# A change to a kernel

A Trainium2 kernel in Tile for eight cores. Each change is traced through the code before it is run; then its result is given, and at the end why.

## The inputs

From the reference program:

~~~python
D_MODEL = 1024
BATCH = 1
SEQ = 512
DEPTH = 2
HEAD_DIM = 64
ROPE_THETA = 10000.0
EPS = 1e-6
NEG = -1e30
D_FF = 4 * D_MODEL
N_MEM = 256
MEM_HEADS = 4
NSA_HEADS = 12
NSA_KV_HEADS = 3
NSA_GQA = NSA_HEADS // NSA_KV_HEADS
CMP_BLOCK = 32
CMP_STRIDE = 16
CMP_HIDDEN = 256
SEL_BLOCK = 64
SEL_TOPK = 16
WINDOW = 512
NSA_Q_BLOCK = 32
SEL_FORCE = 1e9
DIL_PATTERNS = ((128, 1), (512, 4), (2048, 16))
N_DIL_GROUPS = 3
DIL_SLOTS = 8
DIL_Q_BLOCK = 64
N_A_LAYERS = DEPTH // 2
N_B_LAYERS = DEPTH - N_A_LAYERS
MEM_W = MEM_HEADS * HEAD_DIM
A_Q = NSA_HEADS * HEAD_DIM
A_KV = NSA_KV_HEADS * HEAD_DIM
A_GATES = 3 * NSA_HEADS
A_IN = A_Q + 6 * A_KV + MEM_W + A_GATES
A_OUT = A_Q + MEM_W
A_SPLITS = (A_Q, A_Q + A_KV, A_Q + 2 * A_KV, A_Q + 3 * A_KV, A_Q + 4 * A_KV, A_Q + 5 * A_KV, A_Q + 6 * A_KV, A_Q + 6 * A_KV + MEM_W)
B_Q = N_DIL_GROUPS * DIL_SLOTS * HEAD_DIM
B_IN = B_Q + MEM_W
B_OUT = DIL_SLOTS * HEAD_DIM + MEM_W
SHARED_KV = 2 * DIL_SLOTS * HEAD_DIM
~~~

## The kernel

This version passes the check below. Parts that the changes do not touch are left out, as marked.

~~~python
import numpy as np
import concourse.bass as bass
from concourse import mybir
BF = mybir.dt.bfloat16
F32 = mybir.dt.float32
FR = mybir.dt.float32r
I32 = mybir.dt.int32
OP = mybir.AluOpType
AF = mybir.ActivationFunctionType
AX = mybir.AxisListType.X
# ... lines 11 to 16 stand in the diff
        "w_up": (None, None, AXES),
        "w_down": (None, AXES, None),
        "mem": (None, AXES, None),
    }
def _tables():
    half = 32
    inv = 10000.0 ** (-np.arange(half, dtype=np.float32) / half)
    def cs(pos):
        ang = np.asarray(pos, np.float32)[:, None] * inv[None, :]
        c, s = np.cos(ang), np.sin(ang)
# ... lines 27 to 34 stand in the diff
    ropec = np.zeros((8, 12, 128), np.float32)
    rho = np.arange(8) // 2 + 4 * (np.arange(8) % 2)
    keypos = (8 * np.arange(64)[None, :] + rho[:, None]).reshape(-1)
    kp16 = (8 * np.arange(16)[None, :] + rho[:, None]).reshape(-1)
    keyposA = (128 * np.arange(4)[:, None] + kp16[None, :]).reshape(-1)
    n = np.arange(32)
    cend = 16 * n + 31
# ... lines 42 to 49 stand in the diff
            cmk[c, 32 * g:32 * g + 32, g] = np.where(ok[:64].T, 0, NEG)
        flag[c, :, 0] = t >= 31
        ropec[c] = cs(cend[(12 * c + np.arange(12)) % 32])
    s2, jj = np.divmod(np.arange(128), 64)
    bandq = np.zeros((128, 4, 512), np.float32)
    bandk = np.zeros((128, 4, 512), np.float32)
    tq = keypos
    for i in range(4):
        ti = 8 * jj + i + 4 * s2
        d = ti[:, None] - keypos[None, :]
        bandq[:, i] = np.where((d >= 0) & (d <= 128), 0, NEG)
        d = tq[None, :] - ti[:, None]
        bandk[:, i] = np.where((d >= 0) & (d <= 128), 0, NEG)
    t0 = 8 * jj + 4 * s2
    d = t0[:, None] - t0[None, :]
    m1 = np.where(d >= 0, 0, NEG)
# ... lines 66 to 72 stand in the diff
    from contextlib import ExitStack
    with ExitStack() as es:
        cst = es.enter_context(tc.sbuf_pool(name="cst", bufs=1))
        wk = es.enter_context(tc.sbuf_pool(name="wk", bufs=2))
        pp = es.enter_context(tc.psum_pool(name="pp", bufs=8))
        _body(tc, nc, ins, outs, cst, wk, pp)
def _body(tc, nc, ins, outs, cst, wk, pp):
    V, S, G, T, SP = nc.vector, nc.scalar, nc.gpsimd, nc.tensor, nc.sync
    dbg = globals().get("_dbg", lambda *a: None)
# ... lines 82 to 92 stand in the diff
    pid = SP.partition_id()
    rho = SP.snap(pid // 2 + (pid % 2) * 4)
    pidg = G.partition_id()
    rhog = G.snap(pidg // 2 + (pidg % 2) * 4)
    def ps(name="b", dt=F32, n=512):
        return pp.tile([128, n], dt, name=name, tag="b")
    def bc(ap, n):
        p, f = ap.shape
        return ap.unsqueeze(1).to_broadcast([p, n, f])
    def bcl(ap, n):
        return ap.unsqueeze(2).to_broadcast([ap.shape[0], ap.shape[1], n])
    def bcast(dst, src, repeat=None, rearrange=None, sizes=None):
        with tc.collective(replica_groups=GROUPS, shared_outs=[dst], sems=1) as cc:
            (r,) = cc.sems
            inc = cc.remote_dma_broadcast_einops(dst, src, remote_sem=r, repeat=repeat, rearrange=rearrange, sizes=sizes)
            cc.wait_inc(r, inc, acquire=[dst])
    def bcasts(items):
        with tc.collective(replica_groups=GROUPS, shared_outs=[it[0] for it in items], sems=len(items)) as cc:
            incs = [cc.remote_dma_broadcast_einops(d, a, remote_sem=r, **kw) for (d, a, kw), r in zip(items, cc.sems)]
            for (d, a, kw), r, inc in zip(items, cc.sems, incs):
                cc.wait_inc(r, inc, acquire=[d])
# ... lines 114 to 116 left out
    def load(gate, out, in_, depth=3):
        d = SP.dma_start(out=out, in_=in_)
# ... lines 119 to 123 left out
    def dyn(t, i=None):
        return t[bass.ds(pid if i is None else i, 1)].squeeze(0)
    x_r = ins["x"][0].rearrange("(j r) d -> r j d", r=8)
    x2 = cst.tile([128, 1024], BF, name="x2")
    SP.dma_start(out=x2[0:64, :], in_=dyn(x_r, rho))
    idb = cst.tile([128, 128], BF, name="idb")
    S.dma_start(out=idb[:], in_=ident_d[:, :])
# ... lines 131 to 133 left out
    S.dma_start(out=grow[0:16, :], in_=ins["attn_norm"][:, :].rearrange("l (k p) -> (l k) p", p=128))
    S.dma_start(out=grow[16:32, :], in_=ins["mlp_norm"][:, :].rearrange("l (k p) -> (l k) p", p=128))
    S.dma_start(out=grow[32:40, :], in_=ins["kv_norm"][:].rearrange("(k p) -> k p", p=128))
    S.dma_start(out=grow[40:56, :], in_=ins["mem_norm"][:, :].rearrange("l (k p) -> (l k) p", p=128))
    awin = ins["a_w_in"][0].rearrange("(k p) n -> p k n", p=128)
    wkv = cst.tile([128, 8, 1152], BF, name="wkv", tag="W1")
    SP.dma_start(out=wkv[:, 0:2, :], in_=awin[:, 0:2, 768:1920])
    SP.dma_start(out=x2[64:128, :], in_=dyn(x_r, rho))
    for h in range(1, 4):
        SP.dma_start(out=wkv[:, 2 * h:2 * h + 2, :], in_=awin[:, 2 * h:2 * h + 2, 768:1920])
    rope = cst.tile([128, 128], F32, name="rope")
    SP.dma_start(out=rope[:], in_=dyn(dram["rope"]))
# ... lines 146 to 153 left out
    G.dma_start(out=gall[:, 1:4, :], in_=ins["a_k_norm"][0].partition_broadcast(128))
    G.dma_start(out=gall[:, 0, :], in_=ins["a_q_norm"][0].partition_broadcast(128))
    G.dma_start(out=gall[:, 4:6, :], in_=ins["mem_q_norm"][:, :].partition_broadcast(128))
    G.dma_start(out=gall[:, 6:8, :], in_=ins["mem_k_norm"][:, :].partition_broadcast(128))
    wq = cst.tile([128, 8, 1060], BF, name="wq", tag="W2")
    for h in range(2):
        SP.dma_start(out=wq[:, 4 * h:4 * h + 4, 0:768], in_=awin[:, 4 * h:4 * h + 4, 0:768])
        SP.dma_start(out=wq[:, 4 * h:4 * h + 4, 768:1060], in_=awin[:, 4 * h:4 * h + 4, 1920:2212])
    w1r = cst.tile([64, 2, 2, 2, 256], FR, name="w1r", tag="w1r")
# ... lines 163 to 165 left out
    for i in range(2):
        for h in range(2):
            G.dma_start(out=w1r[:, i, h, :, :], in_=w1d[bass.ds(rhog, 1), i, h].squeeze(0).rearrange("a d n -> d a n"))
            SP.dma_start(out=pos[4 * i + 2 * h:4 * i + 2 * h + 2, :], in_=dyn(posd[:, i, h], rho))
    memx = cst.tile([32, 1024], BF, name="memx", tag="xb")
    SP.dma_start(out=memx[:], in_=ins["mem"][0])
    G.dma_start(out=gall[:, 8, :], in_=ins["kv_k_norm"][:].partition_broadcast(128))
    G.dma_start(out=gall[:, 9:12, :], in_=ins["b_q_norm"][0].partition_broadcast(128))
    selb = cst.tile([96, 12], BF, name="selb")
    SP.dma_start(out=selb[:], in_=sel_d[:, :])
    b1 = cst.tile([4, 128], BF, name="b1")
    SP.dma_start(out=b1[:], in_=ins["a_cmp_b1"][0].rearrange("i (h p) -> (i h) p", p=128))
    b2 = cst.tile([12, 2, 64], BF, name="b2")
    SP.dma_start(out=b2[:], in_=ins["a_cmp_b2"][0].partition_broadcast(12))
    w2 = cst.tile([128, 2, 2, 64], BF, name="w2")
    for i in range(2):
# ... lines 182 to 199 stand in the diff
    SP.dma_start(out=cmk[:], in_=dyn(dram["cmk"]))
    wup, wdn = [], []
    wo = cst.tile([128, 8, 1024], BF, name="wo", tag="wo")
    wo_src = ins["a_w_out"][0].rearrange("(c q h d) n -> q d c h n", c=4, q=2, h=2, d=64)
    def load_wo(gate):
        for c in range(4):
            for q in range(2):
                load(gate, wo[64 * q:64 * q + 64, 2 * c:2 * c + 2, :], wo_src[q, :, c])
    def load_mlp(l, gate):
        wup.append(cst.tile([128, 8, 512], BF, name=f"wup{l}", tag="M0"))
        wdn.append(cst.tile([128, 4, 1024], BF, name=f"wdn{l}", tag="M1"))
        wu = ins["w_up"][l].rearrange("(k p) n -> p k n", p=128)
        wd = ins["w_down"][l].rearrange("(k p) n -> p k n", p=128)
# ... lines 213 to 216 left out
    idr = cst.tile([128, 128], FR, name="idr")
    V.tensor_copy(idr[:], idb[:])
    onesb = cst.tile([128, 128], BF, name="onesb")
    V.memset(onesb[:], 1.0)
    hall = cst.tile([128, 3072], FR, name="hall", tag="PT")
# ... lines 222 to 224 left out
    G.memset(hall[0:64, 0:768].bitcast(F32), 0.0)
    sel96 = cst.tile([96, 12], FR, name="sel96")
    V.tensor_copy(sel96[:], selb[:])
    gps = ps("gps", BF)
    T.transpose(gps[:, 0:56], grow[:], idb[0:56, 0:56])
# ... lines 230 to 238 left out
    def mk_tab(a, b, i, rp, p0, p1):
        G.tensor_tensor(out=a[p0:p1], in0=rp[p0:p1, 0:64], in1=gall[p0:p1, i, :], op=OP.mult)
        G.tensor_tensor(out=b[p0:p1, 0:32], in0=rp[p0:p1, 64:96], in1=gall[p0:p1, i, 32:64], op=OP.mult)
        G.tensor_tensor(out=b[p0:p1, 32:64], in0=rp[p0:p1, 96:128], in1=gall[p0:p1, i, 0:32], op=OP.mult)
    kta, ktb, _ = rope_tab("ak1", rope)
    mk_tab(kta, ktb, GV["ak1"], rope, 0, 64)
    mk_tab(kta, ktb, GV["ak2"], rope, 64, 128)
    qta, qtb, _ = rope_tab("aq", rope)
    mk_tab(qta, qtb, GV["aq"], rope, 0, 128)
    cta, ctb, _ = rope_tab("ak0", ropec)
    mk_tab(cta, ctb, GV["ak0"], ropec, 0, 12)
    btab = []
    for nm in ("bq0", "bq1", "bq2", "kk"):
        a, b, _ = rope_tab(nm, rope)
        mk_tab(a, b, GV[nm], rope, 0, 128)
        btab.append((a, b))
    mkg = cst.tile([64, 64], F32, name="mkg")
    G.tensor_copy(mkg[0:32], gall[0:32, GV["mk0"], :])
    G.tensor_copy(mkg[32:64], gall[32:64, GV["mk1"], :])
    mqg = []
    for nm in ("mq0", "mq1"):
        t = cst.tile([128, 64], F32, name="g_" + nm)
        G.tensor_copy(t[:], gall[:, GV[nm], :])
        mqg.append(t)
    def rsqrt(v, p, n):
# ... lines 264 to 266 left out
        V.tensor_scalar(out=t[0:p], in0=v.bitcast(I32), scalar1=1, scalar2=None, op0=OP.logical_shift_right)
        V.tensor_scalar(out=y[0:p].bitcast(I32), in0=t[0:p], scalar1=-1, scalar2=0x5F3759DF, op0=OP.mult, op1=OP.add)
        for _ in range(2):
            V.scalar_tensor_tensor(out=a[0:p], in0=y[0:p], scalar=-0.5, in1=y[0:p], op0=OP.mult, op1=OP.mult)
            V.tensor_tensor(out=a[0:p], in0=a[0:p], in1=v, op=OP.mult)
            V.scalar_tensor_tensor(out=y[0:p], in0=a[0:p], scalar=1.5, in1=y[0:p], op0=OP.add, op1=OP.mult)
        return y
    def norm(U, p, H, epsw):
        sq = wk.tile([128, 512], F32, name="n_sq", bufs=1)
# ... lines 276 to 278 left out
        V.tensor_reduce(out=ss[0:p, 0:H], in_=sqv, axis=AX, op=OP.add)
        v = wk.tile([128, 8], F32, name="n_v")
        V.tensor_scalar(out=v[0:p, 0:H], in0=ss[0:p, 0:H], scalar1=1.0 / 64, scalar2=epsw, op0=OP.mult, op1=OP.add)
        ri = rsqrt(v[0:p, 0:H], p, H)
        un = wk.tile([128, 512], F32, name="n_un", bufs=1)
        unv = un[0:p, 0:H * 64].rearrange("p (h d) -> p h d", d=64)
        V.tensor_tensor(out=unv, in0=U, in1=bcl(ri[0:p, 0:H], 64), op=OP.mult)
        return unv
    def rope_apply(unv, p, H, ta, tbb, outv):
        t1 = wk.tile([128, 512], F32, name="n_t1", bufs=1)
        t1v = t1[0:p, 0:H * 64].rearrange("p (h d) -> p h d", d=64)
        t2 = wk.tile([128, 512], F32, name="n_t2", bufs=1)
        t2v = t2[0:p, 0:H * 64].rearrange("p (h d) -> p h d", d=64)
        G.tensor_tensor(out=t1v, in0=unv, in1=bc(ta, H), op=OP.mult)
        V.tensor_tensor(out=t2v[:, :, 0:32], in0=unv[:, :, 32:64], in1=bc(tbb[:, 0:32], H), op=OP.mult)
        V.tensor_tensor(out=t2v[:, :, 32:64], in0=unv[:, :, 0:32], in1=bc(tbb[:, 32:64], H), op=OP.mult)
        V.tensor_tensor(out=outv, in0=t1v, in1=t2v, op=OP.add)
    def hilo(src, gi, nm, p=128, n=64):
        xg = wk.tile([128, 8, n], F32, name=f"xg{n}", tag="xg", bufs=1)
        hi = wk.tile([128, 8, n], BF, name=f"hi_{nm}", bufs=1)
        lo = wk.tile([128, 8, n], BF, name=f"lo_{nm}", bufs=1)
        V.tensor_tensor(out=xg[:], in0=src, in1=bcl(gcol(gi), n), op=OP.mult)
        S.copy(hi[:], xg[:])
        V.tensor_tensor(out=lo[:], in0=xg[:], in1=hi[:], op=OP.subtract)
        return hi, lo
    xps = ps("xps", BF, 1024)
    for k in range(8):
        T.transpose(xps[:, 64 * k:64 * k + 64], x2[0:64, 128 * k:128 * k + 128], idb[0:64, 0:64])
# ... lines 307 to 309 left out
    S.copy(xT[:], xpv)
    junk = wk.tile([128, 1024], BF, name="junk", tag="yb")
    ssx = cst.tile([128, 1], F32, name="ssx")
    S.activation(junk[:], x2[:], AF.Square, accum_out=ssx[:])
    wx = cst.tile([128, 1], F32, name="wx")
    V.tensor_scalar(out=wx[:], in0=ssx[:], scalar1=1.0 / 1024, scalar2=EPS, op0=OP.mult, op1=OP.add)
    epsw = cst.tile([128, 1], F32, name="epsw")
    V.tensor_scalar(out=epsw[:], in0=wx[:], scalar1=EPS, scalar2=None, op0=OP.mult)
# ... lines 318 to 321 left out
    V.tensor_scalar(out=rxh[:], in0=rx[:], scalar1=0.5, scalar2=None, op0=OP.mult)
    pk = ps("pk")
    pc = ps("pc")
    for k in range(8):
        for t, hl in enumerate((hi, lo)):
            st, sp = (k == 0 and t == 0), (k == 7 and t == 1)
            for b in range(2):
                T.matmul(pk[64 * b:64 * b + 64, 0:384], lhsT=hl[:, k, :], rhs=wkv[:, k, 384 + 384 * b:768 + 384 * b], start=st, stop=sp)
            for b in range(2):
                T.matmul(pc[64 * b:64 * b + 64, 0:192], lhsT=hl[:, k, :], rhs=wkv[:, k, 192 * b:192 * b + 192], start=st, stop=sp)
    w2r = cst.tile([128, 2, 2, 64], FR, name="w2r")
    G.tensor_copy(w2r[:], w2[:])
    cps = ps("cps", BF)
    T.transpose(cps[0:64, 0:8], pos[:], idb[0:8, 0:8])
    T.transpose(cps[:, 8:12], b1[:], idb[0:4, 0:4])
# ... lines 337 to 340 left out
    kvc = cst.tile([128, 3, 64], FR, name="kvc")
    S.activation(kvc[:], pc[:, 0:192].rearrange("p (g d) -> p g d", d=64), AF.Copy, scale=rxa[:])
# ... lines 343 to 347 left out
    for i in range(2):
        for ha in range(4):
            o, x_, sc = kc4v[:, i, ha, :, 0:31], kcv[:, :, i, ha:ha + 61:2], posT[:, 4 * i + ha:4 * i + ha + 1]
            if ha < 2:
                V.tensor_scalar(out=o, in0=x_, scalar1=sc, scalar2=None, op0=OP.add)
# ... lines 353 to 358 left out
    S.copy(hidp[:, 0:256], hp_[0:96, 0:256])
    V.tensor_copy(hidp[:, 256:512], hp_[0:96, 256:512])
    bcast(hidg, hidp, rearrange="R (S c) f -> S (R c) f", sizes={"c": 12})
    vb = cst.tile([128, 3, 66], FR, name="vb")
    V.memset(vb[:].bitcast(F32), 1.0)
    S.activation(vb[:, :, 0:64], pk[:, 192:384].rearrange("p (g d) -> p g d", d=64), AF.Copy, scale=rxa[:])
    Vg = cst.tile([128, 8, 198], FR, name="Vg", tag="Vg")
    kun = norm(pk[:, 0:192].rearrange("p (g d) -> p g d", d=64), 128, 3, epsw[:])
    krp = cst.tile([128, 3, 64], FR, name="krp")
    rope_apply(kun, 128, 3, kta[:], ktb[:], krp[:])
    kps = ps("kps")
    for g in range(3):
# ... lines 371 to 380 stand in the diff
    wqv = wq[:, :, 0:1024].rearrange("p k (h t d) -> p k h t d", t=2, d=64)
    wgv = wq[:, :, 1024:1060].rearrange("p k (h t d) -> p k h t d", t=2, d=3)
    for k in range(8):
        for t, hl in enumerate((hi, lo)):
            st, sp = (k == 0 and t == 0), (k == 7 and t == 1)
            for b in range(2):
                T.matmul(pq[64 * b:64 * b + 64, :], lhsT=hl[:, k, :], rhs=wqv[:, k, :, b, :], start=st, stop=sp)
    for k in range(8):
        for b in range(2):
            T.matmul(pg[64 * b:64 * b + 64, 0:18], lhsT=hi[:, k, :], rhs=wgv[:, k, :, b, :], start=(k == 0), stop=(k == 7))
    pqv = pq[:].rearrange("p (h d) -> p h d", d=64)
    qun = norm(pqv, 128, 8, epsw[:])
# ... lines 393 to 406 stand in the diff
                V.tensor_copy(o, t[0:64, 0:128 * m])
    q_transposes(qrp, qT, 0, 8, None)
    gate = cst.tile([128, 6, 3], F32, name="gate")
# ... lines 410 to 416 stand in the diff
        T.transpose(mps[:, 32 * k:32 * k + 32], memx[:, 128 * k:128 * k + 128], idb[0:32, 0:32])
    mpv = mps[:, 0:256].rearrange("p (k n) -> p k n", k=8)
    mhl = [hilo(mpv, 5 + l, f"m{l}", n=32) for l in range(2)]
    mj = wk.tile([32, 1024], BF, name="mj", tag="yb")
    ssm = wk.tile([128, 1], F32, name="ssm")
    S.activation(mj[:], memx[:], AF.Square, accum_out=ssm[0:32])
    for b in range(1, 4):
        V.tensor_copy(ssm[32 * b:32 * b + 32], ssm[0:32])
    wm = wk.tile([128, 1], F32, name="wm")
    V.tensor_scalar(out=wm[:], in0=ssm[:], scalar1=1.0 / 1024, scalar2=EPS, op0=OP.mult, op1=OP.add)
    epm = wk.tile([128, 1], F32, name="epm")
    V.tensor_scalar(out=epm[:], in0=wm[:], scalar1=EPS, scalar2=None, op0=OP.mult)
# ... lines 429 to 434 left out
                    o = 64 * kv + 32 * l
                    T.matmul(pm[o:o + 32, 0:256], lhsT=mhl[l][t][:, k, :], rhs=wmem[l][:, k, 256 * kv:256 * kv + 256],
                             start=(k == 0 and t == 0), stop=(k == 7 and t == 1), tile_position=(0, o))
    pmv = pm[:, 0:256].rearrange("p (h d) -> p h d", d=64)
    vm = cst.tile([128, 4, 66], FR, name="vm")
    V.memset(vm[64:128].bitcast(F32), 1.0)
    S.activation(vm[64:128, :, 0:64], pmv[64:128], AF.Copy, scale=rm[64:128])
    mun = norm(pmv[0:64], 64, 4, epm[0:64])
    mkr = wk.tile([64, 4, 64], FR, name="mkr", bufs=1)
    V.tensor_tensor(out=mkr[:], in0=mun, in1=bc(mkg[:], 4), op=OP.mult)
    mkt = ps("mkt")
    for h in range(4):
# ... lines 447 to 459 stand in the diff
            s_ = ps("ms")
            for hh in range(2):
                T.matmul(s_[:, 256 * hh:256 * hh + 256], lhsT=qTm[:, hp, :], rhs=KMv[:, 2 * hp + hh, l].rearrange("p k n -> p (k n)"), start=True, stop=True)
            for hh in range(2):
                V.tensor_reduce(out=mx[64 * hh:64 * hh + 64, hp:hp + 1], in_=s_[64 * hh:64 * hh + 64, 256 * hh:256 * hh + 256], axis=AX, op=OP.max)
        ng = wk.tile([128, 2], BF, name="mng")
        V.tensor_scalar(out=ng[:], in0=mx[:], scalar1=-1.0, scalar2=None, op0=OP.mult)
# ... lines 467 to 478 stand in the diff
        S.activation(pT[:], st[:].rearrange("p (k h j) -> p k h j", k=2, h=4), AF.Exp, scale=0.125)
        om = ps("om")
        omv = om[:, 0:264].rearrange("p (h t d) -> p h t d", h=2, t=2)
        for hp in range(2):
            for mk in range(2):
                T.matmul(om[:, 132 * hp:132 * hp + 132], lhsT=pT[:, mk, 2 * hp:2 * hp + 2, :].rearrange("p h j -> p (h j)"),
                         rhs=VMv[:, l, mk, 2 * hp:2 * hp + 2, :].rearrange("p h d -> p (h d)"), start=(mk == 0), stop=(mk == 1))
        rd = wk.tile([128, 2], F32, name="mrd")
        for hh in range(2):
            sl = slice(64 * hh, 64 * hh + 64)
            V.reciprocal(rd[sl], omv[sl, :, hh, 64])
            V.tensor_tensor(out=odst[sl], in0=omv[sl, :, hh, 0:64], in1=bcl(rd[sl], 64), op=OP.mult)
    o_a = cst.tile([128, 8, 64], F32, name="o_a", tag="x2")
    KTv = KT[:].rearrange("p (g b k) n -> p g b k n", g=3, b=2)
    Vgv = Vg[:].rearrange("p (b k) (g d) -> p b k g d", b=2, g=3)
    qTv = qT[:].rearrange("p a (h j) -> p (a h) j", h=2)
    bkv = cst.tile([128, 8, 1024], BF, name="bkv", tag="W1")
    bq01 = cst.tile([128, 8, 1024], BF, name="bq01", tag="W2")
    bkv_src = ins["w_kv_shared"].rearrange("(k p) n -> p k n", p=128)
    bin_ = ins["b_w_in"][0].rearrange("(k p) n -> p k n", p=128)
    def load_b(gate):
        for h in range(4):
# ... lines 501 to 506 stand in the diff
        for hp in range(2):
# ... lines 508 to 516 stand in the diff
        return mm
    def att_exp(g):
# ... lines 519 to 526 stand in the diff
                st = ps("ast")
                off = 0
                for kt in kts:
# ... lines 530 to 537 stand in the diff
        ob = ps("aob")
        obv = ob[:, 0:264].rearrange("p (h b d) -> p h b d", h=2, b=2)
        ot = ps("aot")
        for b in range(2):
            for kt in range(4):
                T.matmul(ot[0:66, 256 * b:256 * b + 256].rearrange("p (h j) -> p h j", h=4)[:, :, 16 * kt:64], lhsT=Vgv[:, b, kt, g, :],
                         rhs=PT[2 * g + b][:, kt, :, 16 * kt:64], start=(kt == 0), stop=(kt == 3), skip_group_check=True)
        ats = wk.tile([66, 512], FR, name="ats", tag=("n_t1", "n_t2")[g % 2], bufs=1)
        S.copy(ats[:], ot[0:66, :])
        for hp in range(2):
            for b in range(2):
                T.matmul(obv[:, hp, b, :], lhsT=ats[:, 256 * b + 128 * hp:256 * b + 128 * hp + 128], rhs=idr[0:66, 0:66], start=True, stop=True)
        cf = wk.tile([128, 2, 2], F32, name="acf")
        V.reciprocal(cf[:], obv[:, :, :, 64])
        V.tensor_tensor(out=cf[:], in0=cf[:], in1=gate[:, 2 * g:2 * g + 2, 1:3], op=OP.mult)
        oo = wk.tile([128, 2, 2, 64], F32, name="aoo", bufs=3)
        for hp in range(2):
            V.tensor_tensor(out=oo[:, hp], in0=obv[:, hp, :, 0:64], in1=bcl(cf[:, hp, :], 64), op=OP.mult)
        V.tensor_tensor(out=oo[:, :, 0, :], in0=oo[:, :, 0, :], in1=oo[:, :, 1, :], op=OP.add)
# ... lines 557 to 560 left out
    PTt = cst.tile([128, 3, 4, 4, 64], FR, name="PTt", tag="PT")
    PT = [PTt[:, i % 3] for i in range(6)]
# ... lines 563 to 569 left out
    V.tensor_tensor(out=hx[:], in0=hs[:, 0:48].rearrange("p (i c) -> p i c", c=12), in1=bcl(b1T[:], 12), op=OP.add)
    h2 = wk.tile([128, 4, 12], F32, name="h2")
    V.tensor_tensor(out=h2[:], in0=hx[:], in1=hx[:], op=OP.mult)
    V.tensor_scalar(out=h2[:], in0=h2[:], scalar1=0.044715, scalar2=1.0, op0=OP.mult, op1=OP.add)
    V.tensor_tensor(out=h2[:], in0=h2[:], in1=hx[:], op=OP.mult)
    S.activation(h2[:], h2[:], AF.Tanh, scale=float(np.sqrt(2 / np.pi)))
    V.tensor_scalar(out=h2[:], in0=h2[:], scalar1=0.5, scalar2=0.5, op0=OP.mult, op1=OP.add)
    hg_ = wk.tile([128, 4, 12], FR, name="hg_")
    V.tensor_tensor(out=hg_[:], in0=h2[:], in1=hx[:], op=OP.mult)
# ... lines 579 to 583 left out
    V.tensor_tensor(out=kcb[:], in0=kcp[0:12, 0:128].rearrange("p (i d) -> p i d", d=64), in1=b2[:], op=OP.add)
    vcb = cst.tile([12, 66], FR, name="vcb")
# ... lines 586 to 590 left out
    kcr = wk.tile([12, 1, 64], FR, name="kcr")
# ... lines 592 to 594 left out
    kcs = cst.tile([64, 12], FR, name="kcs")
    V.tensor_copy(kcs[:], kct[0:64, 0:12])
    KC = cst.tile([64, 8, 12], FR, name="KC")
    VC = cst.tile([96, 66], FR, name="VC")
    bcasts([(KC[:], kcs[:], dict(repeat="R p f -> S p R f")),
            (VC[:], vcb[:], dict(repeat="R p f -> S (R p) f"))])
    dbg("KC", KC[:], [64, 8, 12])
    dbg("VC", VC[:], [96, 66])
    att_scores(2)
    att_pv(0)
    att_exp(1)
    attn_mem(0, qT[:, 6:8, :], o_a[:, 6:8, :])
    att_pv(1)
    att_exp(2)
    att_pv(2)
    cs = ps("cs")
    csv = cs[:, 0:192].rearrange("p (h n) -> p h n", n=32)
# ... lines 612 to 618 stand in the diff
    V.tensor_scalar(out=cng[:], in0=cmx[:], scalar1=-1e28, scalar2=-1.0, op0=OP.max, op1=OP.mult)
# ... lines 620 to 632 stand in the diff
    ocv = oc[:, 0:396].rearrange("p (h d) -> p h d", h=6)
    for h in range(6):
        g = h // 2
        T.matmul(ocv[:, h, :], lhsT=PC[:, g, 128 * (h % 2):128 * (h % 2) + 128], rhs=VC[:], start=True, stop=True)
    cf = wk.tile([128, 6], F32, name="ccf")
    V.tensor_scalar(out=cf[:], in0=ocv[:, :, 64], scalar1=1e-30, scalar2=None, op0=OP.max)
    V.reciprocal(cf[:], cf[:])
    V.tensor_tensor(out=cf[:], in0=cf[:], in1=gate[:, :, 0], op=OP.mult)
    oct_ = wk.tile([128, 6, 64], F32, name="oct", tag="xg", bufs=1)
    V.tensor_tensor(out=oct_[:], in0=ocv[:, :, 0:64], in1=bcl(cf[:], 64), op=OP.mult)
    for g in range(3):
        V.tensor_tensor(out=o_a[:, 2 * g:2 * g + 2, :], in0=osb[g][:, :, 0, :], in1=oct_[:, 2 * g:2 * g + 2, :], op=OP.add)
    dbg("o_a", o_a[:], [128, 8, 64])
    ohi = wk.tile([128, 8, 64], BF, name="ohi", tag="hi_k", bufs=1)
    olo = wk.tile([128, 8, 64], BF, name="olo", tag="lo_k", bufs=1)
    S.copy(ohi[:], o_a[:])
    V.tensor_tensor(out=olo[:], in0=o_a[:], in1=ohi[:], op=OP.subtract)
    oT = []
    for t, src in enumerate((ohi, olo)):
        op_ = ps("otp", BF)
        for c in range(4):
            T.transpose(op_[:, 128 * c:128 * c + 128], src[:, 2 * c:2 * c + 2, :].rearrange("p h d -> p (h d)"), idb[:])
        o_ = cst.tile([128, 8, 64], BF, name=f"oT{t}", tag=("mks", "vm")[t])
        (S.copy if t == 0 else V.tensor_copy)(o_[:].rearrange("p a j -> p (a j)"), op_[:, 0:512])
        oT.append(o_)
# ... lines 658 to 665 left out
    V.tensor_tensor(out=xA[:], in0=yp[:].rearrange("p (k n) -> p k n", k=8), in1=xT[:], op=OP.add)
    dbg("xA", xA[:], [128, 8, 64])
# ... lines 668 to 671 left out
    bq2 = cst.tile([128, 8, 768], BF, name="bq2", tag="KT")
    wbh = cst.tile([64, 8, 1024], BF, name="wbh", tag="wo")
    wbm = cst.tile([128, 2, 1024], BF, name="wbm", tag="qT")
    wbm_src = ins["b_w_out"][0, 512:768].rearrange("(q h d) n -> q d h n", q=2, h=2)
    wbh_src = ins["b_w_out"][0, 0:512].rearrange("(h d) n -> d h n", d=64)
    def load_b2(gate):
        for h in range(2):
            load(gate, bq2[:, 4 * h:4 * h + 4], bin_[:, 4 * h:4 * h + 4, 1024:1792])
        load(gate, bandq, dram["bandq"][:, :, :])
        load(gate, bandk, dram["bandk"][:, :, :])
        load(gate, m12q[:], dram["m12q"][:, :])
        load(gate, m12k[:], dram["m12k"][:, :])
# ... lines 684 to 688 left out
    def stats(xt, nm):
        sq = wk.tile([128, 8, 64], BF, name="st_sq", bufs=1)
        S.activation(sq[:], xt[:], AF.Square)
        return sq
    def mlp(l, xt, last, mid=None, tail=None, done=None):
        hgs = []
        big = cst.tile([128, 3, 2048], BF, name="hgb", tag="PT")
        for h in range(2):
# ... lines 697 to 699 left out
            bcast(hg, hb[:].rearrange("p k n -> p (k n)"), repeat="R p f -> S p R f")
# ... lines 701 to 703 left out
        for k in range(8):
            T.matmul(sp_[:, 0:64], lhsT=onesb[:], rhs=sq[:, k, :], start=(k == 0), stop=(k == 7))
        r2 = wk.tile([128, 64], F32, name="r2", bufs=1)
        V.tensor_scalar(out=r2[:], in0=sp_[:, 0:64], scalar1=1.0 / 1024, scalar2=EPS, op0=OP.mult, op1=OP.add)
# ... lines 708 to 717 left out
        for f in range(4):
            ra = wk.tile([128, 512], BF, name="ra", tag="ajk")
# ... lines 720 to 723 left out
        def down(p):
            yb = wk.tile([128, 8, 2, 64], BF, name="yb")
            for dl in range(2):
# ... lines 727 to 730 left out
                (S.copy if dl == 0 else V.tensor_copy)(yb[:, :, dl, :], dps[:].rearrange("p (r n) -> p r n", n=64))
            rc = wk.tile([128, 8, 128], BF, name="rc")
            bcast(rc[:], yb[:].rearrange("p s d n -> p s (d n)"), rearrange="R p S f -> S p R f")
            rcs[p] = rc
        def total(p):
            sm = ps("sm")
            for r in range(8):
                mm = T.matmul(sm[:, 0:128], lhsT=idb[:], rhs=rcs[p][:, r, :], start=(r == 0), stop=(r == 7))
            t = wk.tile([128, 2, 64], F32, name="mt")
            V.tensor_tensor(out=t[:], in0=sm[:, 0:128].rearrange("p (k n) -> p k n", k=2), in1=bc(r2[:], 2), op=OP.mult)
            V.tensor_tensor(out=xn[:, 2 * p:2 * p + 2, :], in0=t[:], in1=xt[:, 2 * p:2 * p + 2, :], op=OP.add)
# ... lines 742 to 756 left out
    dbg("xB", xB[:], [128, 8, 64])
# ... lines 758 to 760 left out
    sq2 = wk.tile([128, 8, 2, 64], BF, name="sq2", tag="mpT", bufs=1)
    for t in range(2):
        G.tensor_copy(sq2[:, :, t, :], sq[:])
    sqp = ps("sqp")
    for k in range(8):
        T.matmul(sqp[:, 0:2], lhsT=sq2[:, k].rearrange("p t n -> p (t n)"), rhs=onesb[:, 0:2], start=(k == 0), stop=(k == 7))
    wxb = wk.tile([128, 1], F32, name="wxb")
    V.tensor_scalar(out=wxb[:], in0=sqp[:, 0:1], scalar1=1.0 / 1024, scalar2=EPS, op0=OP.mult, op1=OP.add)
    epb = wk.tile([128, 1], F32, name="epb")
    V.tensor_scalar(out=epb[:], in0=wxb[:], scalar1=EPS, scalar2=None, op0=OP.mult)
# ... lines 771 to 773 left out
    bkw = bkv[:, :, 0:512].rearrange("p k (h t d) -> p k h t d", t=2, d=64)
    for k in range(8):
        for t, hl in enumerate((hkh, hkl)):
            for b in range(2):
                T.matmul(pkb[64 * b:64 * b + 64, 0:256], lhsT=hl[:, k, :], rhs=bkw[:, k, :, b, :], start=(k == 0 and t == 0), stop=(k == 7 and t == 1))
    for k in range(8):
        T.matmul(pvb[0:64, :], lhsT=hkh[:, k, :], rhs=bkv[:, k, 512:1024], start=(k == 0), stop=(k == 7))
    vbs = wk.tile([64, 8, 64], BF, name="vbs", tag="hi_k", bufs=1)
    S.activation(vbs[:].rearrange("p h d -> p (h d)"), pvb[0:64, :], AF.Copy, scale=rb[0:64])
    VB = cst.tile([128, 4, 66], BF, name="VB")
    V.memset(VB[:], 1.0)
    VT = cst.tile([64, 8, 64], BF, name="VT")
    bcast(VT[:], vbs[:], rearrange="R p S f -> S p R f")
# ... lines 787 to 793 stand in the diff
    w2_ = bq2[:].rearrange("p k (h t d) -> p k h t d", t=2, d=64)
    for k in range(8):
        for t, hl in enumerate((hah, hal)):
            for b in range(2):
                T.matmul(pq01[64 * b:64 * b + 64, :], lhsT=hl[:, k, :], rhs=w01[:, k, :, b, :], start=(k == 0 and t == 0), stop=(k == 7 and t == 1))
    for k in range(8):
        for t, hl in enumerate((hah, hal)):
            for b in range(2):
                T.matmul(pq2[64 * b:64 * b + 64, 0:384], lhsT=hl[:, k, :], rhs=w2_[:, k, :, b, :], start=(k == 0 and t == 0), stop=(k == 7 and t == 1))
    def send_T(src, x, eng):
        t = ps("bqt")
        for hp in range(4):
            T.matmul(t[0:64, 128 * hp:128 * hp + 128], lhsT=src[:, hp, :], rhs=idr[:], start=True, stop=True)
        eng(qk_s[:, :, x, :], t[0:64, :].rearrange("p (s j) -> p s j", j=64))
    kunb = norm(pkb[:, 0:256].rearrange("p (h d) -> p h d", d=64), 128, 4, epb[:])
    krb = wk.tile([128, 4, 64], FR, name="krb", bufs=1)
    rope_apply(kunb, 128, 4, btab[3][0][:], btab[3][1][:], krb[:])
    send_T(krb, 3, S.copy)
    q01n = norm(pq01[:].rearrange("p (h d) -> p h d", d=64), 128, 8, epb[:])
    for x in range(2):
        qr = wk.tile([128, 4, 64], FR, name="qrb")
        rope_apply(q01n[:, 4 * x:4 * x + 4, :], 128, 4, btab[x][0][:], btab[x][1][:], qr[:])
        send_T(qr, x, S.copy if x else V.tensor_copy)
    q2n = norm(pq2[:, 0:384].rearrange("p (h d) -> p h d", d=64), 128, 6, epb[:])
# ... lines 818 to 833 stand in the diff
    for i in range(4):
        s_ = ps("bs")
        mm = T.matmul(s_[:], lhsT=QKf[:, 0, 128 * i:128 * i + 128], rhs=QKf[:, 3, :], start=True, stop=True)
        if i == 0:
            load_wb(mm)
            load_mlp(1, mm)
        s2 = ps("bs2")
        for x in range(2):
            T.matmul(s2[:, 128 * x:128 * x + 128], lhsT=QKf[:, 1 + x, 128 * i:128 * i + 128], rhs=QKf[:, 3, 128 * i:128 * i + 128], start=True, stop=True)
        jk = wk.tile([128, 512], BF, name="ajk")
        mt = wk.tile([128, 1], F32, name="bmt")
        V.tensor_tensor_reduce(out=jk[:, 0:256], in0=s2[:, 0:256], in1=m12q[:], scale=1.0, scalar=NEG, op0=OP.add, op1=OP.max, accum_out=mt[:])
        jk = wk.tile([128, 512], BF, name="ajk")
# ... lines 847 to 868 stand in the diff
    obv = ob[:, 0:264].rearrange("p (i d) -> p i d", d=66)
    for i in range(4):
        for k in range(4):
            T.matmul(obv[:, i, :], lhsT=PB[:, k, 128 * i:128 * i + 128], rhs=VB[:, k, :], start=(k == 0), stop=False)
        for x in range(2):
            T.matmul(obv[:, i, :], lhsT=P12[:, i, 128 * x:128 * x + 128], rhs=VB[:, i, :], start=False, stop=(x == 1))
    rdb = wk.tile([128, 4], F32, name="rdb", bufs=1)
    V.reciprocal(rdb[:], obv[:, :, 64])
    on = wk.tile([128, 4, 64], BF, name="on", bufs=1)
    V.tensor_tensor(out=on[:], in0=obv[:, :, 0:64], in1=bcl(rdb[:], 64), op=OP.mult)
    otp = ps("otpb", BF)
    for i in range(4):
        T.transpose(otp[0:64, 128 * i:128 * i + 128], on[:, i, :], idb[:])
    oTs = cst.tile([64, 8, 64], BF, name="oTs")
    S.copy(oTs[:].rearrange("p s j -> p (s j)"), otp[0:64, 0:512])
    oTr = cst.tile([64, 8, 64], BF, name="oTr", tag="kTs")
    bcast(oTr[:], oTs[:], rearrange="R p S f -> S p R f")
    omb = wk.tile([128, 2, 64], BF, name="omb", bufs=1)
    attn_mem(1, qTm[:], omb[:])
    omp = ps("omp", BF)
    T.transpose(omp[:, 0:128], omb[:].rearrange("p h d -> p (h d)"), idb[:])
    omT = wk.tile([128, 2, 64], BF, name="omT", bufs=1)
    S.copy(omT[:].rearrange("p h j -> p (h j)"), omp[:, 0:128])
# ... lines 892 to 898 left out
    V.tensor_tensor(out=xC[:], in0=yp[:].rearrange("p (k n) -> p k n", k=8), in1=xB[:], op=OP.add)
    dbg("xC", xC[:], [128, 8, 64])
    outv = out[0].rearrange("(j h i) d -> j i h d", h=2, i=4)
    fogs = [cst.tile([64, 2, 8, 256], BF, name=f"fog{a}", tag=("w1r", "KT")[a]) for a in range(2)]
    def finish(p, xD):
        tp = ps("ftp", BF)
        for dl in range(2):
            T.transpose(tp[0:64, 128 * dl:128 * dl + 128], xD[:, 2 * p + dl, :], idb[:])
        ob_ = wk.tile([64, 256], BF, name="fob")
        S.copy(ob_[:], tp[0:64, 0:256])
        og = fogs[p // 2][:, p % 2]
        bcast(og, ob_[:], repeat="R p f -> S p R f")
        for h in range(2):
            SP.dma_start(out=outv[:, :, h, 256 * p:256 * p + 256], in_=og[:, h:8:2, :])
    mlp(1, xC, True, done=finish)
~~~

## The check

Each version is built for the chip and then run in the instruction-level simulator with its race detector on. The run must end, and the outputs must be finite and agree with the reference within bounds. A version can fail by a data race, a semaphore race, a deadlock, NaN or inf, wrong values, a read of memory that it has not written, or a refusal by the build. The simulator fills memory that was never written with NaN and refuses most reads of bytes that still belong to an earlier tile. Tile gives a tile its slot at its first write; tiles of one tag take their slots in the order in which the code first writes them, while other ready work may be reordered; a deadlock over slots is found when the kernel is built.

## Change 1, to the kernel above

~~~diff
--- before.py
+++ after.py
@@ -11,6 +11,7 @@
 AXES = ("core_a", "core_b", "hbm")
 GROUPS = [list(range(8))]
 NEG = -1e30
+NEG2 = -(2.0 ** 100)
 EPS = 1e-6
 def input_shard_spec():
     return {
@@ -27,8 +28,7 @@
         return np.concatenate([c, c, -s, s], 1).astype(np.float32)
     j = np.arange(64)
     rope = np.zeros((8, 128, 128), np.float32)
-    maskq = np.zeros((8, 128, 512), np.float32)
-    maskk = np.zeros((8, 128, 16), np.float32)
+    maskt = np.zeros((8, 64, 4, 128), np.float32)
     cmq = np.zeros((8, 128, 32), np.float32)
     cmk = np.full((8, 96, 3, 64), NEG, np.float32)
     flag = np.zeros((8, 128, 1), np.float32)
@@ -42,8 +42,7 @@
     for c in range(8):
         t = np.concatenate([8 * j + rho[c], 8 * j + rho[c]])
         rope[c] = cs(t)
-        maskq[c] = np.where(keyposA[None, :] <= t[:, None], 0, NEG)
-        maskk[c] = np.where(kp16[:, None] <= (8 * np.arange(16) + rho[c])[None, :], 0, NEG)
+        maskt[c] = np.where(keyposA[None, :] <= t[:64, None], 0, NEG2).reshape(64, 4, 128)
         ok = (cend[None, :] <= t[:, None]) & (n < 31)[None, :]
         cmq[c] = np.where(ok, 0, NEG)
         for g in range(3):
@@ -66,7 +65,7 @@
     m2 = np.where((d >= 0) & (d % 16 == 0), 0, NEG)
     m12q = np.concatenate([m1, m2], 1)
     m12k = np.concatenate([m1.T, m2.T], 1)
-    return dict(rope=rope, maskq=maskq, maskk=maskk, cmq=cmq, cmk=cmk, flag=flag, ropec=ropec,
+    return dict(rope=rope, maskt=maskt, cmq=cmq, cmk=cmk, flag=flag, ropec=ropec,
                 bandq=bandq, bandk=bandk, m12q=m12q, m12k=m12k)
 def kernel(tc, ins, outs):
     nc = tc.nc
@@ -82,11 +81,11 @@
     out = outs[0]
     np_bf = mybir.dt.np(BF)
     tb = _tables()
-    f32_tabs = ("rope", "flag", "ropec")
+    f32_tabs = ("rope", "flag", "ropec", "maskt")
     dram = {k: nc.inline_tensor(v.astype(np.float32 if k in f32_tabs else np_bf), name="tab_" + k) for k, v in tb.items()}
     ident_d = nc.inline_tensor(np.eye(128, dtype=np.float32).astype(np_bf), name="tab_ident")
     sel_d = nc.inline_tensor(np.tile(np.eye(12, dtype=np.float32), (8, 1)).astype(np_bf), name="tab_sel")
-    oneh = np.zeros((2, 256), np.float32)
+    oneh = np.zeros((128, 256), np.float32)
     oneh[0, :128] = 1
     oneh[1, 128:] = 1
     oneh_d = nc.inline_tensor(oneh.astype(np_bf), name="tab_oneh")
@@ -182,18 +181,17 @@
         SP.dma_start(out=w2[:, i], in_=ins["a_cmp_w2"][0, i].rearrange("(h p) n -> p h n", p=128))
     ropec = cst.tile([12, 128], F32, name="ropec")
     SP.dma_start(out=ropec[:], in_=dyn(dram["ropec"]))
+    KT = cst.tile([128, 24, 128], FR, name="KT", tag="KT")
+    for gb in range(6):
+        SP.dma_start(out=KT[64:128, 4 * gb:4 * gb + 4, :], in_=dyn(dram["maskt"]).bitcast(FR))
     wmem = []
     for l in range(2):
         wmem.append(cst.tile([128, 8, 512], BF, name=f"wmem{l}", tag=f"M{l}"))
         SP.dma_start(out=wmem[l][:], in_=ins["w_mem_kv"][l].rearrange("(k p) n -> p k n", p=128))
-    maskq = cst.tile([128, 512], BF, name="maskq")
-    SP.dma_start(out=maskq[:], in_=dyn(dram["maskq"]))
     flag = cst.tile([128, 1], F32, name="flag")
     SP.dma_start(out=flag[:], in_=dyn(dram["flag"]))
-    oneh = cst.tile([2, 256], BF, name="oneh")
+    oneh = cst.tile([128, 256], BF, name="oneh")
     SP.dma_start(out=oneh[:], in_=oneh_d[:, :])
-    maskk = cst.tile([128, 16], BF, name="maskk")
-    SP.dma_start(out=maskk[:], in_=dyn(dram["maskk"]))
     cmq = cst.tile([128, 32], BF, name="cmq")
     SP.dma_start(out=cmq[:], in_=dyn(dram["cmq"]))
     cmk = cst.tile([96, 3, 64], BF, name="cmk")
@@ -371,10 +369,8 @@
         T.matmul(kps[0:64, 128 * g:128 * g + 128], lhsT=krp[:, g, :], rhs=idr[:], start=True, stop=True)
     kTs = cst.tile([64, 384], FR, name="kTs")
     S.copy(kTs[:], kps[0:64, 0:384])
-    KT = cst.tile([64, 24, 128], FR, name="KT", tag="KT")
-    bcasts([(KT[:].rearrange("p a (r q) -> p a r q", q=16), kTs[:], dict(repeat="R p (a q) -> S p a R q", sizes={"q": 16})),
+    bcasts([(KT[0:64].rearrange("p a (r q) -> p a r q", q=16), kTs[:], dict(repeat="R p (a q) -> S p a R q", sizes={"q": 16})),
             (Vg[:], vb[:].rearrange("p g d -> p (g d)"), dict(repeat="R (b p) f -> S (R p) b f", sizes={"p": 16}))])
-    dbg("KT", KT[:], [64, 24, 128])
     dbg("Vg", Vg[:], [128, 8, 198])
     pq = ps("pq")
     pg = ps("pg")
@@ -393,14 +389,16 @@
     qrp = cst.tile([128, 8, 64], FR, name="qrp")
     rope_apply(qun[:, 0:6, :], 128, 6, qta[:], qtb[:], qrp[:, 0:6, :])
     V.tensor_tensor(out=qrp[:, 6:8, :], in0=qun[:, 6:8, :], in1=bc(mqg[0][:], 2), op=OP.mult)
-    qT = cst.tile([64, 8, 128], FR, name="qT")
+    qT = cst.tile([128, 8, 128], FR, name="qT")
+    G.memset(qT[64:128, 6:8, :].bitcast(F32), 0.0)
+    S.copy(qT[64:128, 0:6, :].rearrange("p a (h j) -> p (a h) j", h=2), bc(idb[64:128, 64:128], 12))
     def q_transposes(src, dst, n0, n1, eng):
         for a in range(n0, n1, 4):
             m = min(4, n1 - a)
             t = ps("qps")
             for h in range(m):
                 T.matmul(t[0:64, 128 * h:128 * h + 128], lhsT=src[:, a + h, :], rhs=idr[:], start=True, stop=True)
-            o = dst[:, a:a + m, :].rearrange("p h n -> p (h n)")
+            o = dst[0:64, a:a + m, :].rearrange("p h n -> p (h n)")
             if (a // 4) % 2 == 0:
                 S.copy(o, t[0:64, 0:128 * m])
             else:
@@ -410,7 +408,6 @@
     S.activation(gate[:], pg[:, 0:18].rearrange("p (h t) -> p h t", t=3), AF.Tanh, scale=rxh[:])
     V.tensor_scalar(out=gate[:], in0=gate[:], scalar1=0.5, scalar2=0.5, op0=OP.mult, op1=OP.add)
     V.tensor_scalar(out=gate[:, :, 0], in0=gate[:, :, 0], scalar1=flag[:], scalar2=None, op0=OP.mult)
-    dbg("qT", qT[:], [64, 8, 128])
     dbg("gate", gate[:], [128, 6, 3])
     mps = ps("mps", BF)
     for k in range(8):
@@ -447,13 +444,13 @@
         T.matmul(mkt[0:64, 64 * h:64 * h + 64], lhsT=mkr[:, h, :], rhs=idr[0:64, 0:64], start=True, stop=True)
     mks = cst.tile([64, 256], FR, name="mks")
     V.tensor_copy(mks[:], mkt[0:64, 0:256])
-    KM = cst.tile([64, 16, 128], FR, name="KM")
+    KM = cst.tile([128, 16, 128], FR, name="KM")
+    G.memset(KM[64:128].bitcast(F32), 0.0)
     VM = cst.tile([128, 4, 264], FR, name="VM")
-    bcasts([(KM[:].rearrange("p a (r q) -> p a r q", q=16), mks[:], dict(repeat="R p (a q) -> S p a R q", sizes={"q": 16})),
+    bcasts([(KM[0:64].rearrange("p a (r q) -> p a r q", q=16), mks[:], dict(repeat="R p (a q) -> S p a R q", sizes={"q": 16})),
             (VM[:], vm[64:128].rearrange("p h d -> p (h d)"), dict(repeat="R (b p) f -> S (R p) b f", sizes={"p": 16}))])
     KMv = KM[:].rearrange("p (h l k) n -> p h l k n", h=4, l=2)
     VMv = VM[:].rearrange("p (l k) (h d) -> p l k h d", l=2, d=66)
-    dbg("KM", KM[:], [64, 16, 128])
     def attn_mem(l, qTm, odst):
         mx = wk.tile([128, 2], F32, name="mmx")
         for hp in range(2):
@@ -467,12 +464,11 @@
         nps = ps("mnp", BF)
         for hp in range(2):
             T.transpose(nps[0:1, 128 * hp:128 * hp + 128], ng[:, hp:hp + 1], idb[:])
-        nT = wk.tile([1, 256], BF, name="mnT")
-        V.tensor_copy(nT[:], nps[0:1, 0:256])
+        V.tensor_copy(mnT[0:1, :], nps[0:1, 0:256])
         st = ps("mst")
         pT = wk.tile([128, 2, 4, 64], FR, name="mpT", bufs=1)
         for mk in range(2):
-            T.matmul(st[:, 256 * mk:256 * mk + 256], lhsT=onesb[0:1, :], rhs=nT[:], start=True, stop=False, skip_group_check=True)
+            T.matmul(st[:, 256 * mk:256 * mk + 256], lhsT=oneh[:, 0:128], rhs=mnT[:], start=True, stop=False, skip_group_check=True)
             for h in range(4):
                 T.matmul(st[:, 256 * mk + 64 * h:256 * mk + 64 * h + 64], lhsT=KMv[:, h, l, mk, :],
                          rhs=qTm[:, h // 2, 64 * (h % 2):64 * (h % 2) + 64], start=False, stop=(h == 3), skip_group_check=True)
@@ -501,6 +497,10 @@
             load(gate, bkv[:, 2 * h:2 * h + 2], bkv_src[:, 2 * h:2 * h + 2])
         for h in range(4):
             load(gate, bq01[:, 2 * h:2 * h + 2], bin_[:, 2 * h:2 * h + 2, 0:1024])
+    nTall = cst.tile([128, 768], BF, name="nTall")
+    G.memset(nTall[:], 0.0)
+    mnT = cst.tile([128, 256], BF, name="mnT")
+    G.memset(mnT[:], 0.0)
     osb, ngs = {}, {}
     def att_scores(g):
         mx = wk.tile([128, 2, 2], F32, name="amx", bufs=3)
@@ -508,9 +508,7 @@
             for b in range(2):
                 s_ = ps("as")
                 mm = T.matmul(s_[:], lhsT=qT[:, 2 * g + hp, :], rhs=KTv[:, g, b].rearrange("p k n -> p (k n)"), start=True, stop=True)
-                jk = wk.tile([128, 512], BF, name="ajk")
-                V.tensor_tensor_reduce(out=jk[:], in0=s_[:], in1=maskq[:], scale=1.0, scalar=NEG, op0=OP.add, op1=OP.max,
-                                       accum_out=mx[:, hp, b:b + 1])
+                V.tensor_reduce(out=mx[:, hp, b:b + 1], in_=s_[:], axis=AX, op=OP.max)
         ng = wk.tile([128, 2, 2], BF, name="ang", bufs=3)
         V.tensor_scalar(out=ng[:], in0=mx[:], scalar1=-1.0, scalar2=None, op0=OP.mult)
         ngs[g] = ng
@@ -519,8 +517,8 @@
         nps = ps("anp", BF)
         for hp in range(2):
             T.transpose(nps[0:2, 128 * hp:128 * hp + 128], ngs[g][:, hp, :], idb[:])
-        nT = wk.tile([2, 4, 64], BF, name="anT")
-        V.tensor_copy(nT[:].rearrange("p h j -> p (h j)"), nps[0:2, 0:256])
+        V.tensor_copy(nTall[0:2, 256 * g:256 * g + 256], nps[0:2, 0:256])
+        nT = nTall[:, 256 * g:256 * g + 256].rearrange("p (h j) -> p h j", h=4)
         for b in range(2):
             pt = PT[2 * g + b]
             for kts in ((0, 1), (2, 3)):
@@ -530,8 +528,7 @@
                     w = 64 - 16 * kt
                     o3 = st[:, off:off + 4 * w].rearrange("p (h j) -> p h j", h=4)
                     T.matmul(o3, lhsT=KTv[:, g, b, kt, :], rhs=qTv[:, 4 * g:4 * g + 4, 16 * kt:64], start=True, stop=False, skip_group_check=True)
-                    T.matmul(o3, lhsT=oneh[:, 128 * b:128 * b + 128], rhs=nT[:, :, 16 * kt:64], start=False, stop=False, skip_group_check=True)
-                    T.matmul(o3[:, :, 0:16], lhsT=idb[:], rhs=bc(maskk[:], 4), start=False, stop=True, skip_group_check=True)
+                    T.matmul(o3, lhsT=oneh[:, 128 * b:128 * b + 128], rhs=nT[:, :, 16 * kt:64], start=False, stop=True, skip_group_check=True)
                     S.activation(pt[:, kt, :, 16 * kt:64], o3, AF.Exp, scale=0.125)
                     off += 4 * w
     def att_pv(g):
@@ -612,7 +609,7 @@
     KCv = KC[:].rearrange("p r c -> p (r c)")
     T.matmul(csv, lhsT=idb[:], rhs=bc(cmq[:], 6), start=True, stop=False, skip_group_check=True)
     for h in range(6):
-        T.matmul(csv[:, h, :], lhsT=qT[:, h, :], rhs=KCv[:, 32 * (h // 2):32 * (h // 2) + 32], start=False, stop=(h == 5), skip_group_check=True)
+        T.matmul(csv[:, h, :], lhsT=qT[0:64, h, :], rhs=KCv[:, 32 * (h // 2):32 * (h // 2) + 32], start=False, stop=(h == 5), skip_group_check=True)
     cmx = wk.tile([128, 6], F32, name="cmx")
     V.tensor_reduce(out=cmx[:], in_=csv, axis=AX, op=OP.max)
     cng = wk.tile([128, 6], BF, name="cng")
@@ -620,13 +617,12 @@
     cnp = ps("cnp", BF, 1024)
     for h in range(6):
         T.transpose(cnp[0:1, 128 * h:128 * h + 128], cng[:, h:h + 1], idb[:])
-    cnT = wk.tile([1, 768], BF, name="cnT", bufs=1)
-    V.tensor_copy(cnT[:], cnp[0:1, 0:768])
+    V.tensor_copy(nTall[0:1, :], cnp[0:1, 0:768])
     PC = cst.tile([96, 3, 256], FR, name="PC")
     for g in range(3):
         st = ps("cst")
-        T.matmul(st[0:96, 0:256], lhsT=KCv, rhs=qT[:, 2 * g:2 * g + 2, :].rearrange("p h j -> p (h j)"), start=True, stop=False)
-        T.matmul(st[0:96, 0:256], lhsT=onesb[0:1, 0:96], rhs=cnT[:, 256 * g:256 * g + 256], start=False, stop=False)
+        T.matmul(st[0:96, 0:256], lhsT=KCv, rhs=qT[0:64, 2 * g:2 * g + 2, :].rearrange("p h j -> p (h j)"), start=True, stop=False)
+        T.matmul(st[0:96, 0:256], lhsT=oneh[:, 0:96], rhs=nTall[:, 256 * g:256 * g + 256], start=False, stop=False)
         T.matmul(st[0:96, 0:256].rearrange("p (h j) -> p h j", h=4), lhsT=idb[0:96, 0:96], rhs=bc(cmk[:, g, :], 4), start=False, stop=True)
         S.activation(PC[:, g, :], st[0:96, 0:256], AF.Exp, scale=0.125)
     oc = ps("oc")
@@ -787,7 +783,8 @@
     S.copy(VB[0:64, :, 0:64], VT[:, 0:8:2, :])
     S.copy(VB[64:128, :, 0:64], VT[:, 1:8:2, :])
     qk_s = cst.tile([64, 8, 4, 64], FR, name="qk_s", tag="W1")
-    qTm = cst.tile([64, 2, 128], FR, name="qTm")
+    qTm = cst.tile([128, 2, 128], FR, name="qTm")
+    G.memset(qTm[64:128].bitcast(F32), 0.0)
     pq01 = ps("pq01")
     pq2 = ps("pq2")
     w01 = bq01[:].rearrange("p k (h t d) -> p k h t d", t=2, d=64)
@@ -818,16 +815,16 @@
     qr = wk.tile([128, 4, 64], FR, name="qrb")
     rope_apply(q2n[:, 0:4, :], 128, 4, btab[2][0][:], btab[2][1][:], qr[:])
     send_T(qr, 2, V.tensor_copy)
-    QK = cst.tile([64, 4, 8, 64], FR, name="QK", tag="PT")
-    bcast(QK[:], qk_s[:].rearrange("p s x j -> p s (x j)"), rearrange="R p S (x j) -> S p x R j", sizes={"x": 4})
+    QK = cst.tile([128, 4, 8, 64], FR, name="QK", tag="PT")
+    G.memset(QK[64:128].bitcast(F32), 0.0)
+    bcast(QK[0:64], qk_s[:].rearrange("p s x j -> p s (x j)"), rearrange="R p S (x j) -> S p x R j", sizes={"x": 4})
     QKf = QK[:].rearrange("p x r j -> p x (r j)")
-    dbg("QK", QKf, [64, 4, 512])
     qmb = wk.tile([128, 2, 64], FR, name="qmb", bufs=1)
     V.tensor_tensor(out=qmb[:], in0=q2n[:, 4:6, :], in1=bc(mqg[1][:], 2), op=OP.mult)
     t = ps("bqm")
     for hp in range(2):
         T.matmul(t[0:64, 128 * hp:128 * hp + 128], lhsT=qmb[:, hp, :], rhs=idr[:], start=True, stop=True)
-    S.copy(qTm[:].rearrange("p h j -> p (h j)"), t[0:64, 0:256])
+    S.copy(qTm[0:64].rearrange("p h j -> p (h j)"), t[0:64, 0:256])
     bmx = wk.tile([128, 4], F32, name="bmx", bufs=1)
     bng = wk.tile([128, 4], BF, name="bng", bufs=1)
     bnp = ps("bnp", BF)
@@ -847,22 +844,22 @@
         V.tensor_tensor_reduce(out=jk[:], in0=s_[:], in1=bandq[:, i, :], scale=1.0, scalar=mt[:], op0=OP.add, op1=OP.max, accum_out=bmx[:, i:i + 1])
         V.tensor_scalar(out=bng[:, i:i + 1], in0=bmx[:, i:i + 1], scalar1=-1.0, scalar2=None, op0=OP.mult)
         T.transpose(bnp[0:1, 128 * i:128 * i + 128], bng[:, i:i + 1], idb[:])
-    bnT = wk.tile([1, 512], BF, name="bnT", bufs=1)
-    V.tensor_copy(bnT[:], bnp[0:1, 0:512])
+    bnT = nTall
+    V.tensor_copy(bnT[0:1, 0:512], bnp[0:1, 0:512])
     PBt = cst.tile([128, 6, 512], BF, name="PBt", tag="Vg")
     PB = PBt[:, 0:4, :]
     P12 = PBt[:, 4:6, :].rearrange("p a (b n) -> p (a b) n", b=2)
     for i in range(4):
         st = ps("bst")
         T.matmul(st[:], lhsT=QKf[:, 3, 128 * i:128 * i + 128], rhs=QKf[:, 0, :], start=True, stop=False)
-        T.matmul(st[:], lhsT=onesb[0:1, :], rhs=bnT[:], start=False, stop=False)
+        T.matmul(st[:], lhsT=oneh[:, 0:128], rhs=bnT[:, 0:512], start=False, stop=False)
         T.matmul(st[:], lhsT=idb[:], rhs=bandk[:, i, :], start=False, stop=True)
         S.activation(PB[:, i, :], st[:], AF.Exp, scale=0.125)
         s2 = ps("bst2")
         T.matmul(s2[:, 0:256], lhsT=idb[:], rhs=m12k[:], start=True, stop=False, skip_group_check=True)
         for x in range(2):
             o_ = s2[:, 128 * x:128 * x + 128]
-            T.matmul(o_, lhsT=onesb[0:1, :], rhs=bnT[:, 128 * i:128 * i + 128], start=False, stop=False, skip_group_check=True)
+            T.matmul(o_, lhsT=oneh[:, 0:128], rhs=bnT[:, 128 * i:128 * i + 128], start=False, stop=False, skip_group_check=True)
             T.matmul(o_, lhsT=QKf[:, 3, 128 * i:128 * i + 128], rhs=QKf[:, 1 + x, 128 * i:128 * i + 128], start=False, stop=(x == 1), skip_group_check=True)
         S.activation(P12[:, i, :], s2[:, 0:256], AF.Exp, scale=0.125)
     ob = ps("bob")
~~~

### Trace

1. Hunks in order.
- Constant `NEG2 = -(2.0 ** 100)` is added.
- Tables `maskq` and `maskk` are replaced by `maskt`, (8, 64, 4, 128). It joins `f32_tabs`, so it stays float32 in DRAM.
- `oneh` grows from 2 to 128 rows.
- `KT` becomes [128, 24, 128] FR, tag "KT". It is first written early, by six SP DMAs into partitions 64 to 127. SBUF tiles `maskq` and `maskk` go.
- The K broadcast targets `KT[0:64]`.
- `qT` becomes 128 partitions: identity below heads 0 to 5, zero below heads 6 and 7.
- `KM`, `qTm` and `QK` become 128 partitions with zeroed lower halves.
- `nTall` [128, 768] BF and `mnT` [128, 256] BF are new in `cst`, zeroed. They replace `anT`, `mnT`, `cnT` and `bnT` in `wk`.
- `att_scores` uses `tensor_reduce`. `att_exp` loses its `maskk` matmul.
- Compressed scores slice `qT[0:64]`. One-row bias matmuls become 128-row ones with `oneh`.

2. `maskt` layout. `maskt[c]` is `keyposA[None, :] <= t[:64, None]`, shape (64, 512), reshaped to (64, 4, 128). Row j is query `8j + rho`. Column 128·kt + 16·r + q is key `128·kt + 8·q + rho[r]`. The broadcast fills `KT[0:64]` as `p a (r q)` with q = 16, so inside one key tile the index is also 16·r + q. The six copies `4 * gb:4 * gb + 4` for gb = 0, 2 and 5 cover indices 0–3, 8–11 and 20–23, and all 24 are written. The table lines up.

3. Does the contraction over 128 rows give q·k plus the mask? Row 64 + j of `qT` comes from `bc(idb[64:128, 64:128], 12)`. This is a [64, 12, 64] view, one at column j of each of the 12 (head, j) groups. Output (h, j) at key n therefore gets exactly `maskt[j, n]`, because the other 63 products are zeros. A power of two has a one-bit mantissa, and 2^100 is about 1.27e30, inside float32. With scale 0.125 a masked score gives exp of a huge negative number, hence 0. For c = 0, j = 0, query `rho` has its own key visible, so every row maximum is a real score. The values are sound.

4. `att_exp` edges. For kt = 0, w = 64; for kt = 3, w = 16. Both matmuls in `o3` cover the whole width, and the bias matmul now carries `stop=True`. The removed matmul covered only the diagonal 16 columns. Columns `16 * kt:64` beyond those 16 have no key in the future, and the mask rows hold 0 there. Equivalent.

5. Who writes the lower halves before they are read? `qT[64:128, 6:8]` and `qT[64:128, 0:6]` are written in full by G and S. `KM[64:128]`, `qTm[64:128]` and `QK[64:128]` are memset whole. `nTall` and `mnT` are memset over all 128 rows before `att_exp` and `attn_mem` are called. `oneh` is loaded whole. No unwritten byte enters a contraction there.

6. Can stale rows of `nTall` disturb a later user? After `att_exp(2)`, rows 0 and 1 hold old negated maxima. The compressed path rewrites row 0 over 768 columns and leaves row 1. Its weights are `oneh[:, 0:96]`, where row 1 is zero, since `oneh[1, 128:] = 1` starts at 128. The layer-B use takes `oneh[:, 0:128]` and rewrites columns 0 to 511 of row 0. Finite leftovers times zero vanish. The reuse is ordered by Tile's access tracking, because it is one named tile.

7. Slots and space. `KT` is 24·128·4 = 12288 bytes per partition whether 64 or 128 partitions are used, equal to `bq2`, 8·768·2 = 12288. Code order in tag "KT" is `KT`, `bq2`, `fog1`, and the earlier first write keeps `KT` first. `QK` needs 4·8·64·4 = 8192 bytes in tag "PT", below the 12288 of `PTt`. `nTall` and `mnT` add 2048 bytes, while `maskq` alone freed 1024 and the four `wk` names freed more. Space does not close anything off.

8. Legality of the added engine operations. GpSimd memsets touch only SBUF. `V.tensor_reduce` reads one PSUM input and writes SBUF. Bias matmuls have BF on both sides, K = 128 on both. `csv` pairs `qT[0:64]` with a 64-row `KCv`. `KMv` and `qTm` both have 128 rows in `attn_mem`, for layer 0 (`qT[:, 6:8, :]`) and layer 1 alike. These pass.

9. Legality of the added DMA. The line is `SP.dma_start(out=KT[64:128, 4 * gb:4 * gb + 4, :], in_=dyn(dram["maskt"]).bitcast(FR))`. Shapes are [64, 4, 128] on both sides. The destination dtype is FR, which is float32r. Does the bitcast on the source make this a plain copy that SP may issue? The Trainium skill, in DMA: Bandwidth & Descriptors, says that a float32r source is read as float32, so that a float32r destination always counts as a cast. It ties casting during a DMA to GpSimd's software path, and says this split is enforced at build time. SP is the hardware path. The `.bitcast(FR)` relabels only the source, which is read as float32 again, so source and destination dtypes differ and the transfer is a cast on SP.

10. Does the unchanged code contradict that? The visible plain DMA into an FR tile is `G.dma_start(out=w1r[:, i, h, :, :], ...)`, on GpSimd. The SP loads shown, such as `wkv`, `wq`, `memx` and `rope`, go to BF or F32 tiles. FR tiles written by transfers from other cores go through `remote_dma_broadcast_einops`, a different call. FR memsets are written as `.bitcast(F32)` on the destination, which the new DMA lacks. Nothing shown sets a plain SP copy into FR beside the rule, so the suspicion stands.

11. Remaining orderings. The six mask DMAs touch partitions 64 to 127 and the broadcast touches 0 to 63, so they do not overlap. The reading matmuls span both, and Tile tracks both writers. No wait is orphaned by the removed `maskq` and `maskk` loads, since their only readers also go.

12. Weighing. Mask arithmetic, layout, zero fill, slots and bias reuse all hold. The one fault is step 9: a DMA on SP whose float32r destination makes it a cast, which only GpSimd may issue. It does not depend on any schedule and arises when the instruction is built, at gb = 0, before anything runs. The forecast is a refusal by the build.

Verdict before the run: the build refuses it (chance of passing: 10 in 100).

### Result

The version was refused by the build.

~~~text
ValueError: only gpsimd can initiate dmas that cast (dtypes that differ, or float32r to float32r), but attempted to cast in_=AP(tensor=DRamTensorHandle(name='tab_maskt', shape=VecI64([8, 64, 4, 128]), dtype=dt.float32r, base_partition=0, manual_sbuf_range=None, manual_base_name=None, donated_from=None), offset=RuntimeValue(val=BinaryOp(left=RuntimeValue(val=RegisterHandle(name="SP_tmp_partition_id_103", engine=SP), min_val=0, max_val=7, guaranteed_mod_val=0, out_of_modulus=1), right=RuntimeValue(val=32768, min_val=32768, max_val=32768, guaranteed_mod_val=0, out_of_modulus=32768), op=mult), min_val=0, max_val=229376, guaranteed_mod_val=0, out_of_modulus=32768), ap=[[512, 64], [128, 4], [1, 128]], const_val=None, runtime_checks=(), dep_tracking_offset=None) to out=AP(tensor=Tile(name='KT_159', shape=VecI64([128, 24, 128]), dtype=dt.float32r, base_partition=0, manual_sbuf_range=None, manual
~~~

## Trying a fix

Step 9 names this fault: the message's `tab_maskt` [8, 64, 4, 128] and `KT_159` are both float32r, on SP. Both ends must be plain F32, so the destination takes the bitcast and the source keeps its own dtype; SP and its `pid` stay.

~~~diff
--- before.py
+++ after.py
@@ -184,5 +184,5 @@
     KT = cst.tile([128, 24, 128], FR, name="KT", tag="KT")
     for gb in range(6):
-        SP.dma_start(out=KT[64:128, 4 * gb:4 * gb + 4, :], in_=dyn(dram["maskt"]).bitcast(FR))
+        SP.dma_start(out=KT[64:128, 4 * gb:4 * gb + 4, :].bitcast(F32), in_=dyn(dram["maskt"]))
     wmem = []
     for l in range(2):
~~~

`maskt` is float32 in DRAM and the destination view is now F32, so the transfer is a plain copy of unchanged bytes, which SP may issue. The FR memsets already write tiles through F32 views. Sizes, slots and counts stay the same. The refusal came at the first of the six copies, so everything after it is unbuilt: the early write of `KT`, the broadcasts into 64 of 128 partitions and the new memsets could still hide a second fault. Chance of passing: 77 in 100.

The patched version passed the check.

The pass confirms that the F32 destination view lets SP issue the six copies, and that the rest of the change builds and agrees with the reference; the patched version was not run on a chip. The patch cures the fault and gives up no part of the change. "Both ends must be plain F32" goes too far: the message lets gpsimd cast, so `G` with `pidg` was another candidate, not run.

## Why change 1 failed

The deciding rule is on the Trainium skill's page DMA: Bandwidth & Descriptors: a cast during a DMA belongs to the GpSimd path, enforced at build time, and a float32r destination always makes one. Before the change no such copy filled `KT`: it was written by the broadcast alone, and the masks went from bfloat16 tables into the BF tiles `maskq` and `maskk`, plain copies that SP may issue.

On a chip. The build refuses this version, so no program exists and nothing reaches a chip.

The trace in hindsight. The forecast was right, by the real cause. Step 9 decided it. Its words "so source and destination dtypes differ" follow the skill page's reading of the source as float32; the message lists the pair as "float32r to float32r". Step 10 rested on the visible loads only, and the result confirms its conclusion. The patched version keeps the layout, mask arithmetic, zero fills and bias reuse of steps 2 to 6, so its pass supports those; steps 7, 8 and 11 likewise. The trace named no second fault, and the run of the patched version showed none.

To carry over. When a change loads a tile by DMA from an engine other than GpSimd, check the dtype of both access patterns: dtypes that differ make a cast, and so does float32r to float32r. For a float32r tile, bitcasting the source to float32r still leaves a cast, while viewing the destination as float32 against a float32 source makes a plain copy.
